# A change to a kernel

A Trainium2 kernel in raw Bass. Each change is traced through the code before it is run; then its result is given, and at the end why.

## The inputs

From the reference program:

~~~python
D_MODEL = 1024
BATCH = 1
SEQ = 256
DEPTH = 1
HEAD_DIM = 64
MIX_WIDTH = D_MODEL
ATT_HEADS = 8
GDN_HEADS = 8
ATT_WIDTH = ATT_HEADS * HEAD_DIM
GDN_WIDTH = GDN_HEADS * HEAD_DIM
MOBA_BLOCK = 256
MOBA_TOPK = 3
MOBA_QCHUNK = 32
GDN_CHUNK = 64
CONV_WIDTH = 4
D_FF = 4 * D_MODEL
REL_BUCKETS = 32
REL_MAX_EXACT = 16
REL_MAX_DIST = 128
EPS = 1e-6
IN_SIZES = [ATT_WIDTH, ATT_WIDTH, ATT_WIDTH, 3 * GDN_WIDTH, GDN_WIDTH, GDN_HEADS, GDN_HEADS]
IN_COLS = sum(IN_SIZES)
DEPTH_2 = 2
N_MIXERS = 2
HG_HEADS = 8
HG_DK = D_MODEL // HG_HEADS
HG_DV = D_MODEL // HG_HEADS
HG_KDIM = HG_HEADS * HG_DK
HG_VDIM = HG_HEADS * HG_DV
HG_CHUNK = 64
N_HGRN = (DEPTH_2 + 1) // 2
LRU_WIDTH = D_MODEL
LRU_BLOCKS = 4
LRU_BW = LRU_WIDTH // LRU_BLOCKS
LRU_C = 8.0
N_LRU = DEPTH_2 // 2
D_FF_2 = ((8 * D_MODEL // 3 + 255) // 256) * 256
_drawn_inputs = setup_inputs
def setup_inputs(seed=0):
    out = dict(first_inputs(seed))
    for name, value in second_inputs(seed + 1).items():
        if name != "x":
            out[name + "_2"] = value
    return out
def setup_inputs(seed=0):
    import zlib
    import numpy as np
    out = dict(_drawn_inputs(seed))
    spreads = {}
    factors = {'norm_mix_2': 3.694,
     'norm_ffn_2': 4.649,
     'norm_final_2': 8.067,
     'hgrn_lb_2': 8.0,
     'hgrn_norm_2': 7.008,
     'lru_conv_b_2': 14.595,
     'lru_ba_2': 64.0,
     'lru_bx_2': 62.279}
    for name, (base, spread) in spreads.items():
        noise = np.random.default_rng([zlib.crc32(name.encode()), seed]).standard_normal(out[name].shape)
        drawn = base * np.exp(spread * noise) if base else spread * noise
        out[name] = __import__('jax').numpy.asarray(drawn.astype(out[name].dtype))
    for name, factor in factors.items():
        out[name] = (out[name] * factor).astype(out[name].dtype)
    return out
~~~

## The kernel

This version passes the check below. Parts that the changes do not touch are left out, as marked.

~~~python
from contextlib import ExitStack
import numpy as np
import concourse.bass as bass
from concourse import mybir
F32 = mybir.dt.float32
F32R = mybir.dt.float32r
I32 = mybir.dt.int32
ALU = mybir.AluOpType
ACT = mybir.ActivationFunctionType
AX = mybir.AxisListType.X
P = 128
S = 256
D = 1024
KT = D // P
HD = 64
CH = 64
EPS = 1e-6
COLS = 256
NSLOT = 3
D_FF = 4096
D_FF2 = 2816
AQ, AK, AV, GQ, GK, GV, GZ, GA, GB = 0, 512, 1024, 1536, 2048, 2560, 3072, 3584, 3592
C_AQ, C_AK, C_AV, C_GQ, C_GK, C_GV, C_AB, C_Z = 0, 2, 4, 6, 8, 10, 12, 13
C_OUT = 15
C_FF = 19
FF_STEPS = D_FF // COLS
C_HF = C_FF + 2 * FF_STEPS
C_HQ, C_HV, C_HG = C_HF + 4, C_HF + 8, C_HF + 12
C_HOUT = C_HF + 16
C_FA = C_HOUT + 4
FF2_STEPS = D_FF2 // COLS
C_LU = C_FA + 3 * FF2_STEPS
C_LA, C_LX = C_LU + 4, C_LU + 5
C_LY = C_LX + 1
C_LOUT = C_LY + 4
C_FB = C_LOUT + 4
N_CHUNKS = C_FB + 3 * FF2_STEPS
VEC = {}
# ... lines 39 to 44 left out
N_VEC = _at
BIAS_W = 384
# ... lines 47 to 73 left out
def build(nc, io):
    ctx = ExitStack()
    def sb(name, shape, dt=F32):
        return ctx.enter_context(nc.sbuf_tensor(name, shape, dt))
    def sem(name):
        return ctx.enter_context(nc.semaphore(name))
    with ctx:
# ... lines 81 to 105 left out
        MIXERS = 17920
        ARENA = MIXERS + BIAS_W + 5 * S
        arena = sb("arena", [P, ARENA])
        bank = [ctx.enter_context(nc.psum_tensor(f"bank{i}", [P, 512], F32)) for i in range(8)]
        STAT = bank[3]
        bias_dram = nc.dram_tensor("bias_dram", (8, P, BIAS_W), F32, kind="Internal").ap()
        def ar(off, *dims):
            n = int(np.prod(dims))
            assert off + n <= ARENA
            v = arena[:, off:off + n]
            if len(dims) == 1:
                return v
            names = "abc"[:len(dims)]
            return v.rearrange(f"p ({' '.join(names)}) -> p {' '.join(names)}",
                               **{c: d for c, d in zip(names[1:], dims[1:])})
        bias_row = arena[0:8, MIXERS:MIXERS + BIAS_W]
        rows = arena[0:40, MIXERS + BIAS_W:ARENA].rearrange("p (a b) -> p a b", a=5)
        def vec(name, k):
            c = VEC[name] + k
            return vecs[:, c:c + 1]
        IDENT, CAUSAL, BLOCK = masks[:, 13, :], masks[:, 14, :], masks[:, 15, :]
# ... lines 127 to 129 left out
        s_whi = sem("s_whi")
# ... lines 131 to 146 left out
        def sg(name):
            if name not in named:
                named[name] = sem("m_" + name)
            return named[name]
        def up_view(w, c0):
            return w.rearrange("(k p) n -> p k n", p=P)[:, :, c0:c0 + COLS]
        def down_view(w, r0):
            return w[r0:r0 + COLS, :].rearrange("(k p) n -> p k n", p=P)
        def slot(t, n, shape):
            v = t[:, n % NSLOT, :]
            return v.rearrange("p (k n) -> p k n", k=8) if shape == "up" else \
                v.rearrange("p (k n) -> p k n", k=2)
# ... lines 159 to 175 left out
        def wait_slot_free(sp, n):
            if not isinstance(n, int) or n >= NSLOT:
                sp.wait_ge(s_wlo, n - NSLOT + 1)
        def load(sp, n, j, kind, w, c0):
            wait_slot_free(sp, n)
            if kind == "up":
                sp.dma_start(slot(raw, j, "up"), w.rearrange("(k p) n -> p k n", p=P)[:, :, bass.ds(c0, COLS)]
                             ).then_inc(s_landed[j % NSLOT], 16)
            else:
                sp.dma_start(slot(raw, j, "down"), w[bass.ds(c0, COLS), :].rearrange("(k p) n -> p k n", p=P)
                             ).then_inc(s_landed[j % NSLOT], 16)
        def landed_count(n):
            return 16 * (n // NSLOT + 1)
        def hi_part(act, n, i=None, on_pool=False):
            if on_pool:
                act.wait_ge(s_whi, n)
            d = 0 if i is None else i * 6
            act.wait_ge(s_landed[n % NSLOT], landed_count(n) + (0 if i is None else i * 32))
            if n == C_AB:
                act.wait_ge(s_ab, 16)
            if n >= NSLOT:
                act.wait_ge(s_used, n - NSLOT + 1 + d)
            if on_pool:
                nc.gpsimd.tensor_copy(w_hi[:, n % NSLOT, :], raw[:, n % NSLOT, :]).then_inc(s_whi, 1)
            else:
                nc.scalar.activation(w_hi[:, n % NSLOT, :], raw[:, n % NSLOT, :], ACT.Copy).then_inc(s_whi, 1)
        def lo_part(dve, n, i=None):
            dve.wait_ge(s_whi, n + 1 + (0 if i is None else i * 6))
            nc.vector.tensor_tensor(w_lo[:, n % NSLOT, :], raw[:, n % NSLOT, :],
                                    w_hi[:, n % NSLOT, :].bitcast(F32), ALU.subtract).then_inc(s_wlo, 1)
        AHEAD = 2
        def exists(n, i):
            return n + (6 * i if isinstance(i, int) else 0) < N_CHUNKS
        def swiglu_rounds(c):
            return (FF2_STEPS - 1) // 2 - (c == C_FB)
        def hi_ahead(act, n, i=None):
            if exists(n + AHEAD, i):
                hi_part(act, n + AHEAD, i)
        def lo_ahead(dve, n, i=None):
            if exists(n + AHEAD, i):
                lo_part(dve, n + AHEAD, i)
        def pair_mm(out, wh, wl, xh, xl, start, stop):
            nc.tensor.matmul(out, wh, xh, start=start, stop=False, skip_group_check=True)
            nc.tensor.matmul(out, wh, xl, start=False, stop=False, skip_group_check=True)
            return nc.tensor.matmul(out, wl, xh, start=False, stop=stop, skip_group_check=True)
# ... lines 221 to 233 left out
        def gemm_tok(pe, n, u, b, prod=None):
            pe.wait_ge(s_wlo, n + 1)
            if u >= 2:
                pe.wait_ge(s_free, u - 1)
            wh, wl = slot(w_hi, n, "up"), slot(w_lo, n, "up")
            for t in range(2):
                o = b[:, t * COLS:(t + 1) * COLS]
                for k in range(8):
                    xh, xl = x_hi[:, k, t * P:(t + 1) * P], x_lo[:, k, t * P:(t + 1) * P]
                    last = pair_mm(o, xh, xl, wh[:, k, :], wl[:, k, :], k == 0, k == 7)
            last.then_inc(s_used, 1)
        def gemm_down(pe, n, hslot, hcount, i=None, dh=0):
            pe.wait_ge(s_wlo, n + 1 + (0 if i is None else i * 6))
            pe.wait_ge(s_hlo, hcount + (0 if i is None else i * dh))
            wh, wl = slot(w_hi, n, "down"), slot(w_lo, n, "down")
            for k in range(2):
                for t in range(KT):
                    last = pair_mm(bank[4 + t // 2][:, (t % 2) * S:(t % 2 + 1) * S],
                                   wh[:, k, t * P:(t + 1) * P], wl[:, k, t * P:(t + 1) * P],
                                   h_hi[:, hslot, k * S:(k + 1) * S], h_lo[:, hslot, k * S:(k + 1) * S],
                                   False, True)
            last.then_inc(s_used, 1)
            return last
        def bank_of(u):
            return bank[u % 2]
        def ff_bank(j):
            return (j - 1) % 3
        def x_parts_hi(act, e, src, used, w=None, ks=range(8), version=None):
            act.wait_ge(s_used, used)
            for k in ks:
                if version is not None and k % 2 == 0:
                    act.wait_ge(s_x, 4 * (version - 1) + k // 2 + 1)
                if w is None:
                    nc.scalar.activation(x_hi[:, k, :], src[:, k, :], ACT.Copy).then_inc(s_xhi, 1)
                else:
                    nc.scalar.activation(x_hi[:, k, :], src[:, k, :], ACT.Copy,
                                         scale=vec(w[0], w[1] + k)).then_inc(s_xhi, 1)
        def x_parts_lo(dve, e, src, w=None, ks=range(8)):
            for k in ks:
                dve.wait_ge(s_xhi, 8 * e + k + 1)
                if w is None:
                    nc.vector.tensor_tensor(x_lo[:, k, :], src[:, k, :], x_hi[:, k, :].bitcast(F32),
                                            ALU.subtract).then_inc(s_xlo, 1)
                else:
                    nc.vector.scalar_tensor_tensor(x_lo[:, k, :], src[:, k, :], vec(w[0], w[1] + k),
                                                   x_hi[:, k, :].bitcast(F32), ALU.mult, ALU.subtract
                                                   ).then_inc(s_xlo, 1)
        SQ = ar(0, KT, S)
        def stat_square(act, r, src, sem_=None, before=0):
            if r:
                act.wait_ge(s_stat, r)
            for j in range(4):
                if sem_ is not None:
                    act.wait_ge(sem_, before + j + 1)
                nc.scalar.activation(SQ[:, 2 * j:2 * j + 2, :], src(j), ACT.Square).then_inc(s_sq, 1)
        def x_pair(j):
            return xT[:, 2 * j:2 * j + 2, :]
        def stat_sum(pe, r):
            if r:
                pe.wait_ge(s_sd, r)
            for k in range(KT):
                if k % 2 == 0:
                    pe.wait_ge(s_sq, 4 * r + k // 2 + 1)
                last = nc.tensor.matmul(STAT[:, 0:S], mean_mat[:, :], SQ[:, k, :], start=(k == 0), stop=(k == KT - 1))
            last.then_inc(s_stat, 1)
        def stat_sqrt(act, r):
            act.wait_ge(s_stat, r + 1)
            if r:
                act.wait_ge(s_rs, r)
            nc.scalar.activation(sd[:, :], STAT[:, 0:S], ACT.Sqrt, bias=eps_t[:, 0:1]).then_inc(s_sd, 1)
        def stat_recip(dve, r):
            dve.wait_ge(s_sd, r + 1)
            nc.vector.reciprocal(rstd[:, :], sd[:, :]).then_inc(s_rs, 1)
            dve.drain()
        rb2 = rstd[:, :].unsqueeze(1).to_broadcast([P, 2, S])
        def b2(b):
            return b[:, :].rearrange("p (a b) -> p a b", a=2)
        def barrier(eng, k):
            eng.drain().then_inc(s_bar, 1)
            eng.wait_ge(s_bar, 4 * (k + 1))
# ... lines 314 to 320 left out
        GP = ar(13312, 12, S + 3)
        HM, HN = ar(0, 8, P), ar(1024, 8, P)
# ... lines 323 to 334 left out
        R_A, R_G, R_T, R_B, R_L = range(5)
        def heads_of(g):
            return (4 * (g // 2) + g % 2, 4 * (g // 2) + g % 2 + 2)
        HX, HB, HQ, HK = ar(0, KT, S), ar(2048, KT, S), ar(4096, KT, S), ar(6144, KT, S)
        HV = ar(8192, 2, D)
        QK = [ar(10240, KT, S), ar(12288, KT, S)]
        HAT = ar(14336, 8, 2, P)
        OFF = ar(16384, 8, P)
        HXs = [HX, ar(17408, KT, S)]
        HG = shared[:, :].rearrange("p (a b) -> p a b", a=KT)
        LU = ar(0, KT, S + 3)
        UC, LY, LR, LI, LA, LE, LB = (ar(2304 + 2048 * j, KT, S) for j in range(7))
        HS = ar(0, KT, S)
        FT = ar(4096, 3, 2 * S)
        FH = ar(5632, 3, 2 * S)
        FU = ar(7168, 3, 2 * S)
        FS = ar(8704, 3, 2 * S)
        yT = ar(2048, KT, S)
        ytok = ar(4096, 2, D)
        H_GATES = FF_STEPS + FF2_STEPS
        U_W1 = 0
        U_OUT = 15
        U_FF = 19
        U_HG = U_FF + FF_STEPS
        U_HOUT = U_HG + 16
        U_FA = U_HOUT + 4
        U_LU = U_FA + 2 * FF2_STEPS
        U_LA = U_LU + 4
        U_LY = U_LA + 8
        U_LOUT = U_LY + 4
        U_FB = U_LOUT + 4
        def done(u):
            for first, c, n in ((U_W1, 0, C_FF + 1), (U_HG, C_HF, 22), (U_LU, C_LU, 4), (U_LY, C_LY, 4), (U_LOUT, C_LOUT, 6)):
                if first <= u < first + n:
                    return c + u - first + 1
            raise ValueError(u)
        def conv_weights(tap, g):
            c = VEC["conv_w"] + 12 * tap + 4 * g
            return vecs[:, c:c + 4].unsqueeze(2).to_broadcast([P, 4, S])
# ... lines 374 to 427 left out
        def _(pool):
# ... lines 429 to 449 left out
            pool.wait_ge(sg("as"), 4)
            for g, dst in enumerate((qT, kT)):
                pool.wait_ge(sg("gp"), g + 1)
                x, tap_term = GP[:, 4 * g:4 * g + 4, :], ar(1024, 4, S)
# ... lines 454 to 494 left out
                    if l == 7:
                        pool.drain()
                        nc.gpsimd.tensor_tensor(x[:, :, 0, :], x[:, :, 0, :],
                                                b[:, :, 1, CH - 1:CH].to_broadcast([P, KT, CH]), ALU.add)
                pool.drain().then_inc(sg("hXp"), 1)
            even_exponents(0)
            for l in range(8):
                if l < 7:
                    even_exponents(l + 1)
                pool.wait_ge(sg("hE"), l + 1)
                if l >= 2:
                    pool.wait_ge(sg("hS"), 4 * (l - 1))
                q, x = QK[l % 2], HXs[l % 2]
                if l < 7:
                    m = 1 << l
                    v = lambda t: t.rearrange("p k (b e m) -> p (k b) e m", e=2, m=m)
                    nc.gpsimd.tensor_tensor(v(q)[:, :, 0, :], v(HK)[:, :, 0, :], v(x)[:, :, 0, :], ALU.mult)
                else:
                    nc.gpsimd.tensor_tensor(q[:, :, 0:P], HK[:, :, 0:P], x[:, :, 0:P], ALU.mult)
                pool.drain().then_inc(sg("hQK"), 1)
            barrier(pool, 4)
            for n in range(C_LY, C_LY + 4):
                hi_part(pool, n + AHEAD, on_pool=True)
            barrier(pool, 5)
        @block.scalar
        def _(act):
            def copy(o, i):
                return nc.scalar.activation(o, i, ACT.Copy)
            act.wait_ge(s_const, 1)
            act.wait_ge(s_vec, 16)
            for n in range(AHEAD):
                hi_part(act, n)
            x_parts_hi(act, 0, xT, 0, ("pre_mix", 0), version=1)
            stat_square(act, 0, x_pair)
            hi_ahead(act, 0)
            stat_sqrt(act, 0)
            act.wait_ge(s_bias[1], 1)
            copy(bias_row[:, :], bank[4][0:8, 0:BIAS_W]).then_inc(s_bias[2], 1)
            def probabilities(hs):
                for h in hs:
                    for qt, (a, b) in enumerate(((0, 256), (256, 384))):
                        j = 2 * h + qt
                        nc.scalar.activation(Lg[:, h, a:b], Lg[:, h, a:b], ACT.Exp, bias=nmx[:, j:j + 1],
                                             accum_out=sums[:, j:j + 1])
            for n in range(1, C_Z):
                hi_ahead(act, n)
                if n == C_GK + 1:
                    act.wait_ge(sg("am"), 1)
                    probabilities(range(4))
                if n == C_GV:
                    probabilities(range(4, 8))
                    act.drain().then_inc(sg("ae"), 1)
            for g, dst in enumerate((qT, kT)):
                act.wait_ge(sg("conv"), g + 1)
                nc.scalar.activation(dst, dst, ACT.Silu).then_inc(sg("silu"), 1)
            act.drain()
            for g, dst in enumerate((qT, kT)):
                nc.scalar.activation(ar(1024 * g, 4, S), dst, ACT.Square).then_inc(sg("gsq"), 1)
            act.wait_ge(sg("ab"), 1)
# ... lines 554 to 602 left out
            barrier(act, 1)
            for n in (C_Z, C_Z + 1):
                hi_ahead(act, n)
            act.wait_ge(sg("z"), 1)
            nc.scalar.activation(zs, zs, ACT.Silu).then_inc(sg("zs"), 1)
# ... lines 608 to 623 left out
            for n in range(C_OUT, C_FF):
                hi_ahead(act, n)
            def norm_then_input(r_post, r, e, version, used, w, first):
                if r_post is not None:
                    stat_square(act, r_post, lambda j: mT[:, 2 * j:2 * j + 2, :], s_mT, 0 if r_post == 1 else 4)
                    stat_sqrt(act, r_post)
                x_parts_hi(act, e, xT, used, w, version=version)
                stat_square(act, r, x_pair)
                hi_ahead(act, first)
                stat_sqrt(act, r)
            def mlp_hi(hslot, count, i=None, d=0):
                act.wait_ge(s_h, count + (0 if i is None else i * d))
                nc.scalar.activation(h_hi[:, hslot, :], FH[:, hslot, :], ACT.Copy).then_inc(s_hhi, 1)
            norm_then_input(1, 2, 2, 2, C_FF, ("pre_mlp", 0), C_FF)
            mlp_hi(0, 1)
            with act.Fori(0, (FF_STEPS - 1) // 3) as i:
                for j in range(3):
                    n = C_FF + 1 + 2 * j
                    hi_ahead(act, n, i)
                    hi_ahead(act, n + 1, i)
                    mlp_hi((j + 1) % 3, j + 2, i, 3)
            hi_ahead(act, C_HF - 1)
            norm_then_input(3, 4, 3, 3, C_HF, ("norm_mix", 0), C_HF)
            barrier(act, 2)
            act.wait_ge(sg("lb"), 1)
            nc.scalar.activation(lbv[:, 2:4, :], lbv[:, 2:4, :], ACT.Exp).then_inc(sg("lbe"), 1)
            for n in range(C_HF + 1, C_HG):
                hi_ahead(act, n)
                if n == C_HF + 4:
                    act.wait_ge(sg("fl"), 1)
# ... lines 654 to 663 left out
            for l in range(8):
# ... lines 665 to 667 left out
                if l == 0:
                    for n in range(C_HG, C_HOUT):
                        hi_ahead(act, n)
                    act.wait_ge(sg("hg"), 1)
                    nc.scalar.activation(HG, HG, ACT.Silu).then_inc(sg("hgs"), 1)
# ... lines 673 to 690 left out
            for n in range(C_HOUT, C_FA):
                hi_ahead(act, n)
            def swiglu_act(c, e, r, version, w, step0, used):
                norm_then_input(None, r, e, version, used, w, c)
                hi_ahead(act, c + 1)
                def step(k, hslot, i=None):
                    d = 0 if i is None else i * 2
                    act.wait_ge(s_g2, k + 1 + d)
                    nc.scalar.activation(FS[:, hslot, :], FT[:, hslot, :], ACT.Silu).then_inc(s_silu, 1)
                    mlp_hi(hslot, k + FF_STEPS + 1, i, 2)
                step(step0, 0)
                def two_steps(i):
                    for j in range(2):
                        n = c + 2 + 3 * j
                        for t in range(3):
                            hi_ahead(act, n + t, i)
                        step(step0 + j + 1, (j + 1) % 2, i)
                with act.Fori(0, swiglu_rounds(c)) as i:
                    two_steps(i)
                if c == C_FB:
                    two_steps(swiglu_rounds(c))
                hi_ahead(act, c + 3 * FF2_STEPS - 1)
            swiglu_act(C_FA, 5, 5, 4, ("norm_ffn", 0), 0, C_FA)
            norm_then_input(None, 6, 6, 5, C_LU, ("norm_mix", 8), C_LU)
# ... lines 715 to 719 left out
            def gate_input_hi(j):
                act.wait_ge(sg("uc"), j + 1)
                if j == 3:
                    act.wait_ge(s_gate, 2)
                nc.scalar.activation(h_hi[:, j % 3, :].rearrange("p (a b) -> p a b", a=2),
                                     UC[:, 2 * j:2 * j + 2, :], ACT.Copy).then_inc(s_hhi, 1)
            def gate_sigmoids(b):
                for gate, (dst, vb) in enumerate(((LR, "ba"), (LI, "bx"))):
                    if b < 3:
                        act.wait_ge(s_gate, 2 * b + gate + 1)
                    else:
                        act.wait_ge(s_used, C_LA + gate + 1)
                    for t in range(2):
                        last = nc.scalar.activation(dst[:, 2 * b + t, :], b2(bank[(U_LA + gate) % 2])[:, t, :],
                                                    ACT.Sigmoid, bias=vec(vb, 2 * b + t))
                    last.then_inc(s_free, 1)
            for j in range(3):
                hi_ahead(act, C_LU + 1 + j)
                gate_input_hi(j)
            hi_ahead(act, C_LA)
            gate_sigmoids(0)
            gate_input_hi(3)
            for b in range(1, 4):
                gate_sigmoids(b)
            hi_ahead(act, C_LX)
            act.drain().then_inc(sg("ri"), 1)
            act.wait_ge(sg("spl"), 1)
            for k in range(KT):
                nc.scalar.activation(LE[:, k, :], LR[:, k, :], ACT.Tanh, scale=lbv[:, 2, k:k + 1])
            for k in range(KT):
                nc.scalar.activation(LA[:, k, :], LR[:, k, :], ACT.Exp, scale=lbv[:, 1, k:k + 1])
            act.drain()
            nc.scalar.activation(LB, LE, ACT.Ln, bias=one_t[:, 0:1])
            nc.scalar.activation(LE, LE, ACT.Sqrt, scale=2.0)
            act.drain().then_inc(sg("le"), 1)
            nc.scalar.activation(LB, LB, ACT.Exp, scale=-0.5).then_inc(sg("ab2"), 1)
            act.wait_ge(sg("ly"), 1)
            nc.scalar.activation(LY, LY, ACT.Gelu_apprx_tanh).then_inc(sg("gelu"), 1)
            act.wait_ge(s_whi, C_LOUT + 2)
            act.wait_ge(s_used, C_LOUT)
            for j in range(4):
                act.wait_ge(sg("lm"), j + 1)
                for k in (2 * j, 2 * j + 1):
                    nc.scalar.activation(x_hi[:, k, :], HS[:, k, :], ACT.Copy).then_inc(s_xhi, 1)
            for n in range(C_LOUT, C_FB):
                hi_ahead(act, n)
            swiglu_act(C_FB, 8, 7, 6, ("norm_ffn", 8), FF2_STEPS, C_FB)
            stat_square(act, 8, x_pair, s_x, 4 * 6)
            stat_sqrt(act, 8)
            act.wait_ge(sg("yt"), 1)
            for j in range(2):
                copy(ytok[:, 0, 512 * j:512 * j + 512], bank[4 + j][:, :])
            act.drain().then_inc(s_y, 1)
            barrier(act, 5)
        @block.tensor
        def _(pe):
            def feat(n, u, **kw):
                gemm_feat(pe, n, u, bank_of(u), **kw)
            pe.wait_ge(s_xin, 32)
            for k in range(KT):
                for i in range(2):
                    last = nc.tensor.transpose(bank[4 + k // 2][:, (k % 2) * S + i * P:(k % 2) * S + (i + 1) * P],
                                               xin[:, i, k * P:(k + 1) * P], IDENT)
                if k % 2:
                    last.then_inc(sg("xt"), 1)
            pe.wait_ge(s_bias[0], 32)
            pe.wait_ge(s_const, 1)
            pe.wait_ge(s_x, 1)
            nc.tensor.matmul(bank[4][0:8, 0:BIAS_W], rel[:, :], hot[:, :], start=True, stop=True
                             ).then_inc(s_bias[1], 1)
            feat(0, 0, prod=0)
            stat_sum(pe, 0)
            for n in range(1, C_AV):
                feat(n, n)
            pe.wait_ge(s_rs, 1)
            pe.wait_ge(s_bias[2], 1)
# ... lines 796 to 801 left out
            def scores(p):
                if p >= 2:
                    pe.wait_ge(sg("al"), p - 1)
                for h2 in range(2):
                    o = bank[4 + 2 * (p % 2) + h2]
                    r = slice(64 * h2, 64 * h2 + 64)
                    nc.tensor.matmul(o[:, 0:256], a_q[r, p, P:S], a_k[r, p, :], start=True, stop=True)
                    last = nc.tensor.matmul(o[:, 256:384], a_q[r, p, 0:P], a_k[r, p, 0:P], start=True, stop=True)
                last.then_inc(sg("as"), 1)
            def prob_t(p):
                if p >= 2:
                    pe.wait_ge(sg("apt"), p - 1)
                for h2 in range(2):
                    h = 2 * p + h2
                    for j in range(3):
                        last = nc.tensor.transpose(bank[4 + 2 * (p % 2) + h2][:, j * P:(j + 1) * P],
                                                   Lg[:, h, j * P:(j + 1) * P], IDENT)
                last.then_inc(sg("at"), 1)
            def weighted_values(p):
                pe.wait_ge(sg("apt"), p + 1)
                for h2 in range(2):
                    h = 2 * p + h2
                    r = slice(64 * h2, 64 * h2 + 64)
                    o = bank[3 - p // 2][r, (p % 2) * S:(p % 2 + 1) * S]
                    pt = PTs[:, p % 2, h2, :]
                    v0, v1 = a_v[:, 0, h * HD:(h + 1) * HD], a_v[:, 1, h * HD:(h + 1) * HD]
                    nc.tensor.matmul(o[:, P:S], v0, pt[:, 0:P], start=True, stop=False)
                    nc.tensor.matmul(o[:, P:S], v1, pt[:, P:2 * P], start=False, stop=True)
                    last = nc.tensor.matmul(o[:, 0:P], v0, pt[:, 2 * P:3 * P], start=True, stop=True)
                last.then_inc(sg("ao"), 1)
            pe.wait_ge(sg("aqk"), 1)
            scores(0)
            scores(1)
            feat(C_GQ, C_GQ)
            scores(2)
            scores(3)
            for n in range(C_GQ + 1, C_AB):
                feat(n, n)
            pe.wait_ge(sg("ap"), 1)
            prob_t(0)
            prob_t(1)
            gemm_feat(pe, C_AB, C_AB, bank_of(C_AB), ntiles=1)
            weighted_values(0)
            prob_t(2)
            weighted_values(1)
            prob_t(3)
            weighted_values(2)
            weighted_values(3)
            pe.wait_ge(s_small, 48)
            barrier(pe, 0)
            for g in range(2):
                pe.wait_ge(sg("gsq"), g + 1)
                for hp in range(4):
                    last = nc.tensor.matmul(bank[4 + 2 * g + hp // 2][:, (hp % 2) * S:(hp % 2 + 1) * S], BLOCK,
                                            ar(1024 * g, 4, S)[:, hp, :], start=True, stop=True)
                last.then_inc(sg("gss"), 1)
            feat(C_Z, C_Z)
            pe.wait_ge(sg("grs"), 2)
            pe.wait_ge(sg("rows"), 1)
            for i in range(2):
                t = slice(i * P, (i + 1) * P)
                nc.tensor.transpose(bank[4][:, i * 8:i * 8 + 8], rows[0:8, R_G, t], IDENT[0:8, 0:8])
                nc.tensor.transpose(bank[5][:, i * 8:i * 8 + 8], rows[32:40, R_B, t], IDENT[32:40, 32:40])
                last = nc.tensor.transpose(bank[4][:, 32 + i * 8:40 + i * 8], rows[0:8, R_L, t], IDENT[0:8, 0:8])
            last.then_inc(sg("colT"), 1)
            for hp in range(4):
                last = nc.tensor.matmul(bank[6 + hp // 2][:, (hp % 2) * S:(hp % 2 + 1) * S], sel[0:8, hp, :],
                                        rows[0:8, R_G, :], start=True, stop=True)
            last.then_inc(sg("gpair"), 1)
            feat(C_Z + 1, C_Z + 1)
            pe.wait_ge(sg("cols"), 1)
            pe.wait_ge(sg("qkn"), 1)
            for hp in range(4):
                last = nc.tensor.matmul(bank[4 + hp // 2][:, (hp % 2) * S:(hp % 2 + 1) * S], sel[32:40, hp, :],
                                        rows[32:40, R_B, :], start=True, stop=True)
            last.then_inc(sg("bpair"), 1)
            pe.wait_ge(sg("EQ"), 1)
            for w, src in enumerate((vT, kT)):
                if w:
                    pe.wait_ge(sg("tk"), 1)
                for i in range(2):
                    for hp in range(4):
                        last = nc.tensor.transpose(bank[6 + i][:, hp * P:(hp + 1) * P],
                                                   src[:, hp, i * P:(i + 1) * P], IDENT)
                last.then_inc(sg("tok"), 1)
            pe.wait_ge(sg("tk"), 2)
            pe.wait_ge(sg("kb"), 1)
            for hf in range(2):
                if hf:
                    pe.wait_ge(sg("lev"), 1)
                for g in range(2):
                    for a, h in enumerate(heads_of(2 * hf + g)):
                        last = nc.tensor.matmul(bank[4 + g][:, a * S:(a + 1) * S], sel[0:8, 4 + h, :],
                                                rows[0:8, R_G, :], start=True, stop=True)
                last.then_inc(sg("gb"), 1)
                pe.wait_ge(sg("DTx"), hf + 1)
                for g in range(2):
                    for dst, rhs in ((4 + g, kbT), (6 + g, qT)):
                        for a, h in enumerate(heads_of(2 * hf + g)):
                            r = slice(64 * (h % 2), 64 * (h % 2) + 64)
                            for i in range(2):
                                t = slice(i * P, (i + 1) * P)
                                q = 2 * a + i
                                last = nc.tensor.matmul(bank[dst][:, q * P:(q + 1) * P], kT[r, h // 2, t],
# ... lines 906 to 931 left out
                for i in range(2):
                    for g in range(2):
                        for a, h in enumerate(heads_of(2 * hf + g)):
                            q = 4 * g + 2 * a + i
                            hh = h - 4 * hf
# ... lines 937 to 943 left out
            for c in range(4):
                i, r = c // 2, slice(64 * (c % 2), 64 * (c % 2) + 64)
                t = slice(c * CH, (c + 1) * CH)
                pe.wait_ge(sg("S"), c + 1)
                for hp in range(4):
# ... lines 949 to 975 left out
            for j in range(4):
                feat(C_OUT + j, U_OUT + j, prod=1 if j == 0 else None)
            stat_sum(pe, 1)
            def open_acc(pe):
                for b in range(4, 8):
                    nc.tensor.matmul(bank[b][:, :], zeros[:, 0:P], zeros[:, :], start=True, stop=False,
                                     skip_group_check=True)
# ... lines 983 to 991 left out
            stat_sum(pe, 3)
            feat(C_HF, U_HG, prod=3)
            stat_sum(pe, 4)
            barrier(pe, 2)
            pe.drain().then_inc(s_bar, 1)
            for j in range(1, 8):
                feat(C_HF + j, U_HG + j)
            pe.wait_ge(s_rs, 5)
            for i in range(2):
# ... lines 1001 to 1005 left out
            for j in range(12, 16):
                feat(C_HF + j, U_HG + j)
            pe.wait_ge(s_bar, 16)
            for l in range(-1, 8):
# ... lines 1010 to 1012 left out
                for b in range(4):
# ... lines 1014 to 1022 left out
                    else:
                        for q in range(4):
                            h, i = 2 * b + q // 2, q % 2
                            t = slice(i * P, (i + 1) * P)
                            lhs = HK if l < 0 else QK[l % 2]
                            rhs = HQ if l < 0 else QK[l % 2]
# ... lines 1029 to 1050 left out
            for j in range(4):
                feat(C_HOUT + j, U_HOUT + j, prod=4 if j == 0 else None)
            def swiglu_pe(c, u, e, r, step0):
                for j in range(2):
                    feat(c + j, u + j, prod=e if j == 0 else None)
                    if j == 0:
                        stat_sum(pe, r)
# ... lines 1058 to 1067 left out
            swiglu_pe(C_FA, U_FA, 5, 5, 0)
            feat(C_LU, U_LU, prod=6)
            stat_sum(pe, 6)
            barrier(pe, 4)
# ... lines 1072 to 1075 left out
            for b in range(4):
                pe.wait_ge(s_hlo, H_GATES + b + 1)
                for gate in range(2):
# ... lines 1079 to 1087 left out
                    last.then_inc(s_used if b == 3 else s_gate, 1)
            pe.wait_ge(s_free, U_LY)
            for j in range(4):
                feat(C_LY + j, U_LY + j)
# ... lines 1092 to 1103 left out
        def _(dve):
            V = nc.vector
            def fence():
                dve.drain()
            def evac_scaled(u, dst):
                dve.wait_ge(s_used, done(u))
                V.tensor_tensor(dst, b2(bank_of(u)), rb2, ALU.mult).then_inc(s_free, 1)
            def evac_tok(u, dst):
                dve.wait_ge(s_used, done(u))
                for i in range(2):
                    last = V.tensor_scalar(dst[:, i, :], bank_of(u)[:, i * COLS:(i + 1) * COLS], rcol[:, i:i + 1],
                                           None, ALU.mult)
                last.then_inc(s_free, 1)
            def add_result(dve, u, j):
                dve.wait_ge(s_used, done(u))
                x = xT[:, 2 * j:2 * j + 2, :]
                V.tensor_tensor(x, x, b2(bank_of(u)), ALU.add).then_inc(s_free, 1)
# ... lines 1121 to 1137 left out
            def biased_logits(p):
                if p == 0:
                    dve.wait_ge(s_bias[3], 32)
                dve.wait_ge(sg("as"), p + 1)
                for h2 in range(2):
                    b, h = bank[4 + 2 * (p % 2) + h2], 2 * p + h2
                    V.scalar_tensor_tensor(Lg[:, h, 0:256], b[:, 0:256], HD ** -0.5, biasM[:, h, :],
                                           ALU.mult, ALU.add)
                    last = V.scalar_tensor_tensor(Lg[:, h, 256:384], b[:, 256:384], HD ** -0.5,
                                                  biasM[:, h, P:S], ALU.mult, ALU.add)
                last.then_inc(sg("al"), 1)
            def maxima():
                fence()
                mx2 = nmx.rearrange("p (h t) -> p h t", t=2)
                V.tensor_reduce(mx2[:, :, 0:1], Lg[:, :, 0:256], AX, ALU.max)
                V.tensor_reduce(mx2[:, :, 1:2], Lg[:, :, 256:384], AX, ALU.max)
                fence()
                V.tensor_scalar(nmx, nmx, -1.0, None, ALU.mult)
                dve.drain().then_inc(sg("am"), 1)
            def normalise():
                dve.wait_ge(sg("ae"), 1)
                V.reciprocal(sums, sums)
                fence()
                sm2 = sums.rearrange("p (h t) -> p h t", t=2)
                V.tensor_tensor(Lg[:, :, 0:256], Lg[:, :, 0:256], sm2[:, :, 0:1].to_broadcast([P, 8, 256]), ALU.mult)
                V.tensor_tensor(Lg[:, :, 256:384], Lg[:, :, 256:384], sm2[:, :, 1:2].to_broadcast([P, 8, P]),
                                ALU.mult)
                dve.drain().then_inc(sg("ap"), 1)
            def transposed(p):
                dve.wait_ge(sg("at"), p + 1)
                if p >= 2:
                    dve.wait_ge(sg("ao"), p - 1)
                for h2 in range(2):
                    last = V.tensor_copy(PTs[:, p % 2, h2, :], bank[4 + 2 * (p % 2) + h2][:, 0:384])
                last.then_inc(sg("apt"), 1)
# ... lines 1173 to 1255 left out
            def col64(c, i):
                return c[:, i, :].unsqueeze(2).to_broadcast([P, 8, HD])
            def h64(t):
                return t.rearrange("p (h d) -> p h d", d=HD)
# ... lines 1260 to 1357 left out
            def add_normed(r, w, e, w_next):
                stat_recip(dve, r)
                for j in range(4):
                    for k in (2 * j, 2 * j + 1):
                        V.scalar_tensor_tensor(mT[:, k, :], mT[:, k, :], vec(w, k), rstd[:, :], ALU.mult, ALU.mult)
                    fence()
                    V.tensor_tensor(x_pair(j), x_pair(j), mT[:, 2 * j:2 * j + 2, :], ALU.add).then_inc(s_x, 1)
                    if j:
                        x_parts_lo(dve, e, xT, w_next, (2 * j - 2, 2 * j - 1))
                x_parts_lo(dve, e, xT, w_next, (6, 7))
            def mlp_lo(hslot, count, i=None, d=0):
                dve.wait_ge(s_hhi, count + (0 if i is None else i * d))
                V.tensor_tensor(h_lo[:, hslot, :], FH[:, hslot, :], h_hi[:, hslot, :].bitcast(F32), ALU.subtract
                                ).then_inc(s_hlo, 1)
            def relu2(n, b, hslot, i=None):
                dve.wait_ge(s_used, n + 1 + (0 if i is None else i * 6))
                ft = FT[:, hslot, :]
                V.tensor_tensor(ft.rearrange("p (a b) -> p a b", a=2), b2(b), rb2, ALU.mult).then_inc(s_free, 1)
                fence()
                V.scalar_tensor_tensor(FH[:, hslot, :], ft, 0.0, ft, ALU.max, ALU.mult).then_inc(s_h, 1)
# ... lines 1378 to 1399 left out
            LBV, OML = lbv[:, 0, :], lbv[:, 4, :]
# ... lines 1401 to 1435 left out
            for j in range(4):
                lo_ahead(dve, C_HV + j)
                evac_tok(U_HG + 8 + j, HV[:, :, j * COLS:(j + 1) * COLS])
            barrier(dve, 3)
# ... lines 1440 to 1457 left out
            def decayed_q(l):
                dve.wait_ge(sg("hE"), l + 1)
                q, x = QK[l % 2], HXs[l % 2]
                if l < 7:
                    m = 1 << l
                    v = lambda t: t.rearrange("p k (b e m) -> p (k b) e m", e=2, m=m)
                    V.tensor_tensor(v(q)[:, :, 1, :], v(HQ)[:, :, 1, :], v(x)[:, :, 1, :], ALU.mult)
                else:
                    V.tensor_tensor(q[:, :, P:S], HQ[:, :, P:S], x[:, :, P:S], ALU.mult)
                dve.drain().then_inc(sg("hQd"), 1)
            def place(l, semname, first):
                m = (IDENT if l < 0 else masks[:, l, :]).bitcast(I32).unsqueeze(1).to_broadcast([P, 4, P])
                for b in range(4):
                    dve.wait_ge(sg(semname), first + b + 1)
                    V.copy_predicated(HAT[:, 2 * b:2 * b + 2, :, :].rearrange("p h i t -> p (h i) t"), m,
                                      bank[4 + b][:, :].rearrange("p (a b) -> p a b", a=4)).then_inc(sg("hC"), 1)
                fence()
            odd_exponents(0)
            for j in range(4):
                lo_ahead(dve, C_HG + j)
                evac_scaled(U_HG + 12 + j, HG[:, 2 * j:2 * j + 2, :])
            dve.drain().then_inc(sg("hg"), 1)
            dve.wait_ge(sg("HAT0"), 1)
# ... lines 1481 to 1489 left out
            for b in range(4):
                dve.wait_ge(sg("ho"), b + 1)
                pair = slice(2 * b, 2 * b + 2)
                V.scalar_tensor_tensor(HX[:, pair, :], b2(bank[4 + b]), vec("hg_w", 0), HG[:, pair, :],
                                       ALU.mult, ALU.mult).then_inc(sg("hog"), 1)
            fence()
            for b in range(4):
                dve.wait_ge(sg("hrs"), b // 2 + 1)
                pair = slice(2 * b, 2 * b + 2)
                V.tensor_tensor(HX[:, pair, :], HX[:, pair, :], HQ[:, pair, :], ALU.mult).then_inc(sg("hm"), 1)
                if b:
                    x_parts_lo(dve, 4, HX, None, (2 * b - 2, 2 * b - 1))
            x_parts_lo(dve, 4, HX, None, (6, 7))
            for j in range(4):
                lo_ahead(dve, C_HOUT + j)
                add_result(dve, U_HOUT + j, j)
                dve.drain().then_inc(s_x, 1)
            def swiglu_dve(c, u, e, r, w, step0):
                x_parts_lo(dve, e, xT, w)
                lo_ahead(dve, c)
                stat_recip(dve, r)
                h0 = FF_STEPS + step0 + (4 if c == C_FB else 0)
                def gate(n, uu, hslot, i=None):
                    dve.wait_ge(s_used, n + 1 + (0 if i is None else i * 6))
                    V.tensor_tensor(FT[:, hslot, :].rearrange("p (a b) -> p a b", a=2), b2(bank_of(uu)), rb2,
                                    ALU.mult).then_inc(s_free, 1)
                    dve.drain().then_inc(s_g2, 1)
                def up(n, uu, hslot, i=None):
                    dve.wait_ge(s_used, n + 1 + (0 if i is None else i * 6))
                    V.tensor_tensor(FU[:, hslot, :].rearrange("p (a b) -> p a b", a=2), b2(bank_of(uu)), rb2,
                                    ALU.mult).then_inc(s_free, 1)
                    fence()
                def hidden(k, hslot, i=None):
                    dve.wait_ge(s_silu, k + 1 + (0 if i is None else i * 2))
                    V.tensor_tensor(FH[:, hslot, :], FS[:, hslot, :], FU[:, hslot, :], ALU.mult).then_inc(s_h, 1)
                gate(c, u, 0)
                lo_ahead(dve, c + 1)
                up(c + 1, u + 1, 0)
                hidden(step0, 0)
                mlp_lo(0, h0 + 1)
                def two_steps(i):
                    for j in range(2):
                        n, uu, hs = c + 2 + 3 * j, u + 2 + 2 * j, (j + 1) % 2
                        lo_ahead(dve, n, i)
                        gate(n, uu, hs, i)
                        lo_ahead(dve, n + 1, i)
                        up(n + 1, uu + 1, hs, i)
                        hidden(step0 + j + 1, hs, i)
                        lo_ahead(dve, n + 2, i)
                        mlp_lo(hs, h0 + j + 2, i, 2)
                with dve.Fori(0, swiglu_rounds(c)) as i:
                    two_steps(i)
                if c == C_FB:
                    two_steps(swiglu_rounds(c))
                lo_ahead(dve, c + 3 * FF2_STEPS - 1)
            def add_acc(chunks, e=None, w=None):
                dve.wait_ge(s_used, chunks)
                for j in range(4):
                    V.tensor_tensor(x_pair(j), x_pair(j), b2(bank[4 + j]), ALU.add).then_inc(s_x, 1)
                    if e is not None and j:
                        x_parts_lo(dve, e, xT, w, (2 * j - 2, 2 * j - 1))
                if e is not None:
                    x_parts_lo(dve, e, xT, w, (6, 7))
            swiglu_dve(C_FA, U_FA, 5, 5, ("norm_ffn", 0), 0)
            add_acc(C_LU, 6, ("norm_mix", 8))
            lo_ahead(dve, C_LU)
            stat_recip(dve, 6)
            barrier(dve, 4)
            V.memset(LU[:, :, 0:3], 0.0)
            def gate_input_lo(j):
                dve.wait_ge(s_hhi, H_GATES + j + 1)
                V.tensor_tensor(h_lo[:, j % 3, :].rearrange("p (a b) -> p a b", a=2), UC[:, 2 * j:2 * j + 2, :],
                                h_hi[:, j % 3, :].bitcast(F32).rearrange("p (a b) -> p a b", a=2), ALU.subtract
                                ).then_inc(s_hlo, 1)
            for j in range(4):
                if j:
                    lo_ahead(dve, C_LU + j)
                evac_scaled(U_LU + j, LU[:, 2 * j:2 * j + 2, 3:3 + S])
                fence()
                for k in (2 * j, 2 * j + 1):
# ... lines 1570 to 1579 left out
            gate_input_lo(3)
            lo_ahead(dve, C_LA)
            dve.wait_ge(sg("lam"), 1)
            y, z, z2, acc = lbv[:, 3, :], lbv[:, 0, :], lbv[:, 1, :], lbv[:, 2, :]
# ... lines 1584 to 1588 left out
            fence()
            V.tensor_tensor(z2, z, z, ALU.mult)
            fence()
            V.tensor_scalar(acc, z2, 1.0 / 17, 1.0 / 15, ALU.mult, ALU.add)
            for c in (13, 11, 9, 7, 5, 3, 1):
                fence()
                V.tensor_tensor(acc, acc, z2, ALU.mult)
                fence()
                V.tensor_scalar(acc, acc, 1.0 / c, None, ALU.add)
            fence()
            V.scalar_tensor_tensor(acc, acc, 2.0, z, ALU.mult, ALU.mult)
            V.tensor_scalar(y, vecs[:, VEC["lam"]:VEC["lam"] + 8], -1.0, 0.0, ALU.mult, ALU.max)
            fence()
            V.tensor_tensor(y, y, acc, ALU.add)
            fence()
            V.tensor_scalar(lbv[:, 1, :], y, -8.0, None, ALU.mult)
            V.tensor_scalar(lbv[:, 2, :], y, 8.0, None, ALU.mult)
            dve.drain().then_inc(sg("spl"), 1)
            lo_ahead(dve, C_LX)
            dve.wait_ge(sg("ri"), 1)
            V.tensor_tensor(LI, LI, UC, ALU.mult)
            for j in range(4):
                lo_ahead(dve, C_LY + j)
                evac_scaled(U_LY + j, LY[:, 2 * j:2 * j + 2, :])
            dve.drain().then_inc(sg("ly"), 1)
            dve.wait_ge(sg("le"), 1)
            V.tensor_tensor(LI, LI, LE, ALU.mult)
            fence()
            dve.wait_ge(sg("ab2"), 1)
            def scanned_lo(j):
                for k in (2 * j, 2 * j + 1):
                    dve.wait_ge(s_xhi, 8 * 7 + k + 1)
                    V.tensor_tensor(x_lo[:, k, :], HS[:, k, :], x_hi[:, k, :].bitcast(F32), ALU.subtract
                                    ).then_inc(s_xlo, 1)
            for j in range(4):
                t = slice(2 * j, 2 * j + 2)
                V.tensor_tensor(LI[:, t, :], LI[:, t, :], LB[:, t, :], ALU.mult)
                fence()
                for k in (2 * j, 2 * j + 1):
                    V.tensor_tensor_scan(LR[:, k, :], LA[:, k, :], LI[:, k, :], 0.0, ALU.mult, ALU.add)
                fence()
                dve.wait_ge(sg("gelu"), 1)
                V.tensor_tensor(HS[:, t, :], LR[:, t, :], LY[:, t, :], ALU.mult)
                dve.drain().then_inc(sg("lm"), 1)
                if j:
                    scanned_lo(j - 1)
            scanned_lo(3)
            for j in range(4):
                lo_ahead(dve, C_LOUT + j)
                add_result(dve, U_LOUT + j, j)
                dve.drain().then_inc(s_x, 1)
            swiglu_dve(C_FB, U_FB, 8, 7, ("norm_ffn", 8), FF2_STEPS)
            add_acc(N_CHUNKS)
            stat_recip(dve, 8)
            for k in range(KT):
                V.scalar_tensor_tensor(yT[:, k, :], xT[:, k, :], vec("final", k), rstd[:, :], ALU.mult, ALU.mult
                                       ).then_inc(sg("y"), 1)
            dve.wait_ge(sg("yt"), 2)
            for j in range(2):
                V.tensor_copy(ytok[:, 1, 512 * j:512 * j + 512], bank[6 + j][:, :])
            dve.wait_ge(s_y, 1)
            dve.drain().then_inc(s_y, 1)
            barrier(dve, 5)
_WEIGHTS = ["w_in", "w_out", "w_up", "w_down", "hgrn_w_in_2", "hgrn_w_out_2", "lru_w_in_2", "lru_wa_2",
            "lru_wx_2", "lru_w_out_2", "ffn_w_in_2", "ffn_w_out_2"]
_OTHERS = ["x"]
def lay_out(inputs):
    a = {n: np.ascontiguousarray(inputs[n]) for n in _WEIGHTS + _OTHERS}
    def columns(v):
        v = np.asarray(v)
        return v.reshape(-1, P).T
# ... lines 1660 to 1670 left out
def program(nc, arrays):
    io = {n: nc.dram_tensor(f"in_{n}", a.shape, mybir.dt.from_np(a.dtype), kind="ExternalInput").ap()
          for n, a in arrays.items()}
    io["out"] = nc.dram_tensor("result", (1, S, D), F32, kind="ExternalOutput").ap()
    build(nc, io)
def kernel(**inputs):
    import concourse.bacc as bacc
    from concourse.bass_utils import run_bass_kernel_spmd
    nc = bacc.Bacc("TRN2", target_bir_lowering=False, num_devices=1)
    arrays = lay_out(inputs)
    program(nc, arrays)
    r = run_bass_kernel_spmd(nc, [{f"in_{n}": a for n, a in arrays.items()}], core_ids=[0])
    return r.results[0]["result"]
~~~

## The check

Each version is built for the chip and then run in the instruction-level simulator with its race detector on. The run must end, and the outputs must be finite and agree with the reference within bounds. A version can fail by a data race, a semaphore race, a deadlock, NaN or inf, wrong values, a read of memory that it has not written, or a refusal by the build. The simulator fills memory that was never written with NaN and refuses most reads of bytes that still belong to an earlier tile.

## Change 1, to the kernel above

~~~diff
--- before.py
+++ after.py
@@ -753,14 +753,15 @@
             nc.scalar.activation(LE, LE, ACT.Sqrt, scale=2.0)
             act.drain().then_inc(sg("le"), 1)
             nc.scalar.activation(LB, LB, ACT.Exp, scale=-0.5).then_inc(sg("ab2"), 1)
-            act.wait_ge(sg("ly"), 1)
-            nc.scalar.activation(LY, LY, ACT.Gelu_apprx_tanh).then_inc(sg("gelu"), 1)
-            act.wait_ge(s_whi, C_LOUT + 2)
+            for i, t in enumerate((slice(0, 6), slice(6, 8))):
+                act.wait_ge(sg("ly"), i + 1)
+                nc.scalar.activation(LY[:, t, :], LY[:, t, :], ACT.Gelu_apprx_tanh).then_inc(sg("gelu"), 1)
             act.wait_ge(s_used, C_LOUT)
             for j in range(4):
                 act.wait_ge(sg("lm"), j + 1)
                 for k in (2 * j, 2 * j + 1):
                     nc.scalar.activation(x_hi[:, k, :], HS[:, k, :], ACT.Copy).then_inc(s_xhi, 1)
+            act.wait_ge(s_whi, C_LOUT + 2)
             for n in range(C_LOUT, C_FB):
                 hi_ahead(act, n)
             swiglu_act(C_FB, 8, 7, 6, ("norm_ffn", 8), FF2_STEPS, C_FB)
@@ -847,6 +848,7 @@
             prob_t(3)
             weighted_values(2)
             weighted_values(3)
+            feat(C_Z, C_Z)
             pe.wait_ge(s_small, 48)
             barrier(pe, 0)
             for g in range(2):
@@ -855,7 +857,7 @@
                     last = nc.tensor.matmul(bank[4 + 2 * g + hp // 2][:, (hp % 2) * S:(hp % 2 + 1) * S], BLOCK,
                                             ar(1024 * g, 4, S)[:, hp, :], start=True, stop=True)
                 last.then_inc(sg("gss"), 1)
-            feat(C_Z, C_Z)
+            feat(C_Z + 1, C_Z + 1)
             pe.wait_ge(sg("grs"), 2)
             pe.wait_ge(sg("rows"), 1)
             for i in range(2):
@@ -868,7 +870,6 @@
                 last = nc.tensor.matmul(bank[6 + hp // 2][:, (hp % 2) * S:(hp % 2 + 1) * S], sel[0:8, hp, :],
                                         rows[0:8, R_G, :], start=True, stop=True)
             last.then_inc(sg("gpair"), 1)
-            feat(C_Z + 1, C_Z + 1)
             pe.wait_ge(sg("cols"), 1)
             pe.wait_ge(sg("qkn"), 1)
             for hp in range(4):
@@ -1607,7 +1608,7 @@
             lo_ahead(dve, C_LX)
             dve.wait_ge(sg("ri"), 1)
             V.tensor_tensor(LI, LI, UC, ALU.mult)
-            for j in range(4):
+            for j in range(3):
                 lo_ahead(dve, C_LY + j)
                 evac_scaled(U_LY + j, LY[:, 2 * j:2 * j + 2, :])
             dve.drain().then_inc(sg("ly"), 1)
@@ -1627,12 +1628,17 @@
                 for k in (2 * j, 2 * j + 1):
                     V.tensor_tensor_scan(LR[:, k, :], LA[:, k, :], LI[:, k, :], 0.0, ALU.mult, ALU.add)
                 fence()
-                dve.wait_ge(sg("gelu"), 1)
+                dve.wait_ge(sg("gelu"), 2 if j == 3 else 1)
                 V.tensor_tensor(HS[:, t, :], LR[:, t, :], LY[:, t, :], ALU.mult)
                 dve.drain().then_inc(sg("lm"), 1)
-                if j:
-                    scanned_lo(j - 1)
+                if j == 1:
+                    evac_scaled(U_LY + 3, LY[:, 6:8, :])
+                    dve.drain().then_inc(sg("ly"), 1)
+                if j >= 2:
+                    scanned_lo(j - 2)
+            scanned_lo(2)
             scanned_lo(3)
+            lo_ahead(dve, C_LY + 3)
             for j in range(4):
                 lo_ahead(dve, C_LOUT + j)
                 add_result(dve, U_LOUT + j, j)
~~~

### Trace

1. The diff, hunk by hunk.
 - Act, LRU tail: one `Gelu` on LY becomes two, `LY[:, 0:6]` after `ly`≥1 and `LY[:, 6:8]` after `ly`≥2. Each increments `gelu`. The wait `s_whi >= C_LOUT + 2` moves below the four `x_hi` pairs.
 - PE: `feat(C_Z, C_Z)` (u=13, bank 1) moves ahead of the `s_small` wait and barrier 0.
 - PE: `feat(C_Z + 1, C_Z + 1)` (u=14, bank 0) takes the place after `gss`, ahead of the `grs` and `rows` waits.
 - PE: the old `feat(C_Z + 1)` after `gpair` is removed.
 - DVE: the LY evacuation loop covers j=0..2 only.
 - DVE: in the scan loop, `gelu` must be 2 at j=3. Evacuation of U_LY+3 and the second `ly` follow j=1. `scanned_lo` lags by two. `lo_ahead(dve, C_LY + 3)` comes after `scanned_lo(3)`.

2. Gelu halves, by hand. DVE evacuates pairs 0, 1, 2 into `LY[:, 0:6]`, then `dve.drain().then_inc(sg("ly"), 1)` gives ly=1. Act computes Gelu on tiles 0..5 and gelu becomes 1.
 DVE j=0 reads `LY[:, 0:2]`, j=1 reads `2:4` and j=2 reads `4:6`, all with gelu≥1. After j=1, DVE writes `LY[:, 6:8]` and drains, so ly=2. Act then runs on 6..7 and gelu=2. j=3 waits for 2 and reads `6:8`. Every tile has its evacuation, its Gelu and its product, in that order. Both increments of `gelu` come from act, whose queue is strict FIFO by the Trainium skill's PSUM page, and the second also needs ly=2. The first wait is therefore met by the first half only.

3. Question: do act and DVE wait on each other in a circle? Act increments `ab2` before its first `ly` wait, so DVE's `dve.wait_ge(sg("ab2"), 1)` passes. Act's wait ly≥2 needs DVE to finish j=0 and j=1, which need gelu=1 only.
 The evacuation at j=1 waits `s_used >= done(U_LY + 3)`. By `done`, that is C_LY+3+1 = C_LOUT. PE's `feat(C_LY+3)` needs s_wlo ≥ C_LY+4, from `lo_part(C_LY+3)`, made by `lo_ahead(C_LY + 1)` in the shortened loop. If `gemm_feat` (body left out) waits as `gemm_tok` does, it also needs s_free ≥ u-1, which means pair U_LY+1 evacuated, also in that loop.
 At j=2, `scanned_lo(0)` is the first use of `s_xhi`. Act reaches those copies after gelu=2, s_used≥C_LOUT and lm≥1, all available by then. No circle.

4. Question: are the x parts still complete? `scanned_lo` runs at j=2 for 0, at j=3 for 1, and then explicitly for 2 and 3. That is eight k values in order, each waiting `8 * 7 + k + 1`. `s_xlo` gets its eight increments. x_hi is written only after `act.wait_ge(s_used, C_LOUT)`, so every earlier product that read x_hi and x_lo has ended. The moved `s_whi` wait guards no x bytes.

5. Question: does the moved `s_whi` wait still keep the Pool and act increments apart? Pool makes hi parts C_LY+2 through C_LOUT+1, ending at s_whi = C_LOUT+2. Act's next increment is in `hi_ahead(act, C_LOUT)`, for chunk C_LOUT+2. The wait still stands directly above that loop, so the order is kept.
 Pool's last part needs s_used ≥ C_LOUT-1 and its landed chunk. That chunk's load waits s_wlo ≥ C_LOUT-1, supplied by earlier lo parts. Neither depends on the delayed call.

6. Question: does delaying `lo_part(C_LOUT+1)` starve anyone? PE's `feat(C_LOUT)` needs s_wlo = C_LOUT+1, from `lo_ahead(C_LY + 2)`, which stays in the loop. `feat(C_LOUT+1)` needs C_LOUT+2, the delayed part, and DVE reaches it without any LOUT product.
 Act's `hi_ahead(C_LOUT)` needs chunk C_LOUT+2 landed, which needs s_wlo ≥ C_LOUT, already met. Increments stay in chunk order: C_LOUT+1 before `lo_ahead(C_LOUT)` makes C_LOUT+2. The destination slot's former reader is chunk C_LOUT-2; the hi part's s_used wait and the s_whi wait cover it.

7. Banks in the tail. U_LOUT = U_LY+4, so U_LY+3 has the other parity from U_LOUT. U_LOUT+1 reuses the bank of U_LY+3, and with the `u - 1` rule needs s_free ≥ U_LOUT, which counts exactly the moved evacuation. LY at 4352..6399 does not meet HS at 0..2047 or LR at 6400..8447.

8. `feat(C_Z)` before barrier 0. It needs s_wlo ≥ 14, so `lo_part(13)`, that is `lo_ahead(11)`. Act's `for n in range(1, C_Z): hi_ahead(act, n)` makes hi parts through 14, ahead of act's conv waits and any barrier. Hi 13 waits s_used≥11 and hi 14 waits s_used≥12; the products of chunks 10 and 11 precede this point on PE.
 The DVE lines for lo 13 and lo 14 are left out. Printed loops elsewhere pair `lo_ahead(n)` with the evacuation of n. Act waits for `ab` before its printed barrier 1, and barrier 0 for act must lie in left-out lines after that wait. C_AB's product is thus apparently evacuated before barrier 0, with evacuation 11 before it. No printed line puts lo 13 behind the barrier, so no printed line makes a circle.

9. Banks at the new places. `weighted_values` writes banks 3 and 2, `prob_t` banks 4..7, gss banks 4..7, colT banks 4 and 5, gpair banks 6 and 7. C_Z writes bank 1 and C_Z+1 bank 0. Bank 1 last held u=11; with the `u - 1` rule u=13 waits s_free≥12, so u=11 is evacuated. Bank 0 last held C_AB (u=12); u=14 waits s_free≥13. PE's printed lines between the old and new places touch no bank 0 or 1.

10. `feat(C_Z+1)` ahead of `grs`. It needs lo 14, by the pairing `lo_ahead(12)`, next to C_AB's evacuation. The inputs x_hi and x_lo still hold epoch 0, since the next x epoch waits on later use counts. s_used counts keep their order 13, 14, 15.
 A remaining question: did a DVE wait on s_used≥14 or 15 silently order something after gss, colT or gpair? Those groups have their own `gss`, `colT` and `gpair` increments, attached to their last matmul. TensorE matmuls complete in program order, as the Trainium skill's TensorE page says, so each covers its group. The readers are in left-out lines, so this stays a risk without a printed fault.

11. Legality: the new activations are plain SBUF slices of existing tiles with equal in and out shapes. The evacuation operand is unchanged.

12. Weighing. The tail closes on printed waits. The riskiest new access is Gelu on `LY[:, 6:8]` against the evacuation and the j=3 product, closed by `act.wait_ge(sg("ly"), i + 1)` and `dve.wait_ge(sg("gelu"), 2 if j == 3 else 1)`. The leftover doubt is the left-out DVE order around lo 13, lo 14 and barrier 0, where a hang would be the likely failure. The forecast is a pass.

Verdict before the run: it passes the check (chance of passing: 80 in 100).

### Result

The version passed the check.

## Why change 1 passed

A near version deadlocked:

~~~text
DeadlockException: Deadlock detected!
simulate(): machine quiescent with 43 timeline(s) still parked — deadlock:
  core 0 I-1245: parked on SemWait { wait: SyncWait { sync_type: semaphore, id: 200, ant_name: Some("m_ly"), wait_mode: sem_ge_imm, wait_value: Some(1), wait_reg: None }, receive_overhead_ns: 8 }
  core 0 I-291: parked on SemWait { wait: SyncWait { sync_type: semaphore, id: 106, ant_name: Some("s_wlo"), wait_mode: sem_ge_imm, wait_value: Some(116), wait_reg: None }, receive_overhead_ns: 0 }
[cut]
~~~

From that version to this one (the hunks that bear on the fault; 2 others are left out):

~~~diff
--- before.py
+++ after.py
@@ -514,5 +514,5 @@
                 pool.drain().then_inc(sg("hQK"), 1)
             barrier(pool, 4)
-            for n in range(C_LY + 1, C_LY + 3):
+            for n in range(C_LY, C_LY + 4):
                 hi_part(pool, n + AHEAD, on_pool=True)
             barrier(pool, 5)
@@ -755,8 +754,7 @@
             act.drain().then_inc(sg("le"), 1)
             nc.scalar.activation(LB, LB, ACT.Exp, scale=-0.5).then_inc(sg("ab2"), 1)
-            act.wait_ge(sg("ly"), 1)
-            nc.scalar.activation(LY, LY, ACT.Gelu_apprx_tanh).then_inc(sg("gelu"), 1)
-            act.wait_ge(s_whi, C_LOUT + 1)
-            hi_ahead(act, C_LY + 3)
+            for i, t in enumerate((slice(0, 6), slice(6, 8))):
+                act.wait_ge(sg("ly"), i + 1)
+                nc.scalar.activation(LY[:, t, :], LY[:, t, :], ACT.Gelu_apprx_tanh).then_inc(sg("gelu"), 1)
             act.wait_ge(s_used, C_LOUT)
             for j in range(4):
@@ -1610,5 +1609,5 @@
             dve.wait_ge(sg("ri"), 1)
             V.tensor_tensor(LI, LI, UC, ALU.mult)
-            for j in range(4):
+            for j in range(3):
                 lo_ahead(dve, C_LY + j)
                 evac_scaled(U_LY + j, LY[:, 2 * j:2 * j + 2, :])
@@ -1630,10 +1629,15 @@
                     V.tensor_tensor_scan(LR[:, k, :], LA[:, k, :], LI[:, k, :], 0.0, ALU.mult, ALU.add)
                 fence()
-                dve.wait_ge(sg("gelu"), 1)
+                dve.wait_ge(sg("gelu"), 2 if j == 3 else 1)
                 V.tensor_tensor(HS[:, t, :], LR[:, t, :], LY[:, t, :], ALU.mult)
                 dve.drain().then_inc(sg("lm"), 1)
-                if j:
-                    scanned_lo(j - 1)
+                if j == 1:
+                    evac_scaled(U_LY + 3, LY[:, 6:8, :])
+                    dve.drain().then_inc(sg("ly"), 1)
+                if j >= 2:
+                    scanned_lo(j - 2)
+            scanned_lo(2)
             scanned_lo(3)
+            lo_ahead(dve, C_LY + 3)
             for j in range(4):
                 lo_ahead(dve, C_LOUT + j)
~~~

The place most easily broken is chunk 115 (`C_LOUT + 1`). Its lo part waits `s_whi` ≥ 116, so whoever makes its hi part must not wait for an increment that DVE raises only after that lo part. Here Pool makes it: `for n in range(C_LY, C_LY + 4)` gives hi parts 112 to 115. The last one needs landed chunk 115, whose load waits `s_wlo` ≥ 113, and `s_used` ≥ 113. Neither waits for Gelu.

In the near version Pool made only 113 and 114. Act made 115 by `hi_ahead(act, C_LY + 3)`, after `act.wait_ge(sg("ly"), 1)`. DVE's loop `range(4)` called `lo_ahead(dve, C_LY + j)` for chunk 115 at j=3, before it raised `ly`. DVE therefore waited for act and act for DVE. The message prints act's side, `m_ly` ≥ 1. The DVE wait falls in the cut part. The parked `s_wlo` ≥ 116 also misses lo part 115; likely it is the load of chunk 118.

The passing kernel already had Pool's four hi parts. This version also calls lo part 115 after `scanned_lo(3)`, past both `ly` increments. The second Gelu is ordered by `ly` ≥ 2 and `gelu` ≥ 2. The deciding rule comes from the code's semaphore counts; the message shows act's side of the circle and a wait that lo part 115 would have met.

The trace in hindsight. The forecast was right. Steps 5 and 6 decided it: Pool reaches hi part 115 (`s_whi` 116 = `C_LOUT + 2`) without the delayed lo call, and the delayed lo part needs no LOUT product. Steps 2 and 3 close the split Gelu. Steps 8, 9 and 10 rested on left-out lines: the DVE code around lo parts 13 and 14 and barrier 0, the body of `gemm_feat`, and the readers of the moved PE groups. The pass settles the step 8 hang doubt, and step 10's ordering doubt, for the simulator only; a chip run is not run.

To carry over. When work that feeds a staged pipeline is moved between engines or past a handshake, check that each lo part's hi part is made by an engine that is not waiting for the increment DVE raises after that lo part.
